# A change to a kernel

A Trainium2 kernel in raw Bass. Each change is traced through the code before it is run; then its result is given, and at the end why.

## The inputs

From the reference program:

~~~python
D_MODEL = 1024
BATCH = 1
SEQ = 512
DEPTH = 2
GRID_W = 64
EPS = 1e-6
Q_BLOCK = 128
ROPE_THETA = 10000.0
NEG_INF = -1e30
N_GROUPS = 4
GROUP_WIDTH = D_MODEL // N_GROUPS
MIX_WIDTH = N_GROUPS * GROUP_WIDTH
D_FF = 256 * ((8 * D_MODEL // 3 + 255) // 256)
NA_HEAD_DIM = 64
NA_HEADS = GROUP_WIDTH // NA_HEAD_DIM
NA_KH = 8
NA_KW = 16
MLA_HEADS = 4
MLA_V = GROUP_WIDTH // MLA_HEADS
MLA_NOPE = 64
MLA_ROPE = 32
MLA_Q_RANK = D_MODEL // 4
MLA_KV_RANK = D_MODEL // 8
DIFF_HEADS = 4
DIFF_V = GROUP_WIDTH // DIFF_HEADS
DIFF_QK = DIFF_V // 2
GQA_HEADS = 4
GQA_KV_HEADS = 2
GQA_DIM = GROUP_WIDTH // GQA_HEADS
T5_BUCKETS = 32
T5_MAX_DIST = 128
A_IN = 3 * NA_HEADS * NA_HEAD_DIM
B_IN = MLA_Q_RANK + MLA_KV_RANK + MLA_ROPE
C_IN = 3 * DIFF_HEADS * DIFF_V
D_IN = (GQA_HEADS + 2 * GQA_KV_HEADS) * GQA_DIM
IN_WIDTH = A_IN + B_IN + C_IN + D_IN
IN_SPLITS = [A_IN, A_IN + B_IN, A_IN + B_IN + C_IN]
DEPTH_2 = 1
D_MIX = D_MODEL
D_GROUP = D_MIX // 4
HEAD_DIM = 64
def setup_inputs(seed=0):
    out = dict(first_inputs(seed))
    for name, value in second_inputs(seed + 1).items():
        if name != "x":
            out[name + "_2"] = value
    return out
def setup_inputs(seed=0):
    import zlib
    import numpy as np
    out = dict(_drawn_inputs(seed))
    spreads = {}
    factors = {'na_q_norm': 2.801,
     'na_k_norm': 3.006,
     'mla_q_lat_norm': 3.06,
     'mla_q_norm': 3.273,
     'mla_k_norm': 2.911,
     'diff_q_norm': 3.804,
     'diff_k_norm': 3.815,
     'gqa_q_norm': 3.039,
     'b_forget_2': 46.28,
     'rwkv_w2_2': 8.0,
     'rwkv_a0_2': 4.501,
     'rwkv_a2_2': 4.441,
     'rwkv_ln_g_2': 5.867,
     'rwkv_ln_b_2': 8.0,
     'lru_conv_b_2': 4.053,
     'lru_b_a_2': 64.0,
     'lru_b_x_2': 50.524}
    for name, (base, spread) in spreads.items():
        noise = np.random.default_rng([zlib.crc32(name.encode()), seed]).standard_normal(out[name].shape)
        drawn = base * np.exp(spread * noise) if base else spread * noise
        out[name] = jnp.asarray(drawn.astype(out[name].dtype))
    for name, factor in factors.items():
        out[name] = (out[name] * factor).astype(out[name].dtype)
    return out
~~~

## The kernel

This version passes the check below. Parts that the changes do not touch are left out, as marked.

~~~python
from contextlib import ExitStack
import numpy as np
import concourse.bass as bass
from concourse import mybir
F32 = mybir.dt.float32
F32R = mybir.dt.float32r
ALU = mybir.AluOpType
ACT = mybir.ActivationFunctionType
AX = mybir.AxisListType
P = 128
D = 1024
S = 512
# ... lines 13 to 18 left out
KD = D // P
KF = F // P
T = S // P
HEADS = 4
HD = G // HEADS
NA_KH, NA_KW = 8, 16
NOPE, ROPE = 64, 32
QKD = NOPE + ROPE
Q_RANK, KV_RANK = D // 4, D // 8
DQK = HD // 2
# ... lines 29 to 38 left out
PW = 256
# ... lines 40 to 42 left out
N_FFN = 2 * N_HALF
IN_BLOCKS = [[(NA_QK, 2 * PW)], [(GQ_QK, 2 * PW)], [(C_Q, B_IN)], [(DF_QK, 2 * PW)], [(NA_V, PW), (DF_V, PW)]]
IN_WIDTH = [sum(w for _, w in pieces) for pieces in IN_BLOCKS]
assert sum(IN_WIDTH) == IN_W and G == PW == Q_RANK and max(IN_WIDTH) == 2 * PW
N_IN = 2 * len(IN_BLOCKS)
N_PROJ = N_IN * T
N_COPY = len(IN_BLOCKS) * T
KB = KD // 2
PAN_IN = N_FFN
PAN_LAT = PAN_IN + N_IN
PAN_OUT = PAN_LAT + 1
PAN_FFN2 = PAN_OUT + D // PW
N_PAN = PAN_FFN2 + N_FFN
assert KH % 2 and KD % 2 == 0
# ... lines 57 to 64 left out
for _name, _n in (("mla_q_norm", QKD), ("mla_k_norm", QKD), ("gqa_q_norm", HD), ("gqa_k_norm", HD),
                  ("diff_lambda", 4 * DQK), ("lambda_init", 1), ("one_less_init", 1)):
    ROWS[_name] = sum(n for _, n in ROWS.values()), _n
N_ROWS = sum(n for _, n in ROWS.values())
SEGS = [(NA_QK, 0, 8, HD), (C_Q, 8, 1, Q_RANK), (C_Q + Q_RANK, 9, 1, KV_RANK), (DF_QK, 10, 16, DQK),
# ... lines 70 to 73 left out
def attention_pairs():
    tiles = range(T)
    na, mla = ([(m, i, (h, h + 1)) for h in (0, 2) for i in tiles] for m in ("na", "mla"))
    gqa = [("gqa", i, (h, h + 2)) for h in (0, 1) for i in tiles]
    diff = [("diff", i, (2 * h, 2 * h + 1)) for h in range(HEADS) for i in tiles]
    pairs = list(na)
    for n in range(2 * T):
        pairs += [diff[n], gqa[n]]
    rest, last = diff[2 * T:], list(mla)
# ... lines 83 to 86 left out
PAIRS = attention_pairs()
N_P = len(PAIRS)
DIFF = [p for p, x in enumerate(PAIRS) if x[0] == "diff"]
MIXERS = ["na", "gqa", "diff", "mla"]
MIX_AT = {"na": 0, "mla": 1, "diff": 2, "gqa": 3}
TILE_END = {m: [max(p for p, x in enumerate(PAIRS) if x[0:2] == (m, i)) for i in range(T)] for m in MIXERS}
FIRST = {m: min(p for p, x in enumerate(PAIRS) if x[0] == m) for m in MIXERS}
RING = 3
TURN_LAG, MIX_LAG = 2, 3
OUT_SPLIT = N_P - 3
GN_ROOT, GN_SCALE, GN_TURN = MIX_LAG + 1, MIX_LAG + 2, MIX_LAG + 4
GROUPS = {"na": SEGS[0:1], "gqa": SEGS[4:5], "lat": SEGS[1:3], "diff": SEGS[3:4]}
# ... lines 99 to 112 stand in the diff
N_TURNED = len(TURNS)
TURN_FREED = {"up": "up", "na": "turn", "lat": "turn", "diff": "turn", "gqa": "turn", "mla": "turn"}
N_TP = sum(TURN_FREED.get(k) == "turn" for k, _, _ in TURNS)
TURNS_BY_STEP = {}
for _n, (_, _, _at) in enumerate(TURNS):
# ... lines 118 to 124 stand in the diff
    return k if rest == 0 and 0 <= k < n else None
def turn_at(kind, j):
    return [x[0:2] for x in TURNS].index((kind, j))
def turns_freed(n):
    kinds = [TURN_FREED.get(k, "y") for k, _, _ in TURNS[0:n + 1]]
    return kinds[n], kinds.count(kinds[n])
def turn_bank(n):
    kind, j, _ = TURNS[n]
    return {"na": j % 2, "lat": j % 2, "diff": j % 2, "y diff": 1 - j, "y mla": 1 - j}.get(kind, 1)
# ... lines 134 to 157 left out
IN2_STEPS = [(n, kind, at, t) for n, (kind, at) in enumerate(IN2_KINDS)
             for t in range({"tok": T, "lora": 1}.get(kind, 2))]
# ... lines 160 to 164 left out
LORA_STEP = next(m for m, x in enumerate(IN2_STEPS) if x[1] == "lora")
def in2_step(kind, at, t=1):
    return next(m for m, x in enumerate(IN2_STEPS) if x[1:] == (kind, at, t))
# ... lines 168 to 199 left out
def at_layer(l, per_layer, n):
    return l * per_layer + n
# ... lines 202 to 207 left out
def build_program(nc, A, out):
    ctx = ExitStack()
    with ctx:
# ... lines 211 to 221 left out
        h_hi = sb("h_hi", [P, KD, S], F32R)
        h_lo_at = place[0]
        h_lo = sb("h_lo", [P, KD, S], F32R)
# ... lines 225 to 262 left out
        total = sb("total", [P, 8])
        share = sb("share", [P, 8])
        ratio = sb("ratio", [P, 1])
        lam = sb("lam", [P, 4])
        junk = sb("junk", [P, G])
        gain_rope = sb("gain_rope", [P, 2, T, 2 * ROPE])
        rope_ms = sb("rope_ms", [P, T])
        proj = wide[:, 0:T * IN_W].rearrange("p (t n) -> p t n", t=T)
        x_tok = wide[:, 0:T * D].rearrange("p (t n) -> p t n", t=T)
        qk_T = work[:, :].rearrange("p (j s) -> p j s", j=KF)
        DF_T, GQ_T, MQ_T, LAT_T, NA_T = 0, 4, 16, 16, 18
        assert LAT_T * S >= 4 * PAN and NA_T + 4 == KF
        def mk_tile(l):
            return 8 + 4 * (slot(l, PAN_OUT) == 0)
        lat_T = [qk_T[:, LAT_T, :], qk_T[:, LAT_T + 1, :], wide[:, T * IN_W:T * IN_W + S]]
        mix_rows = mixed[:, :, :, :].rearrange("p a t n -> p (a t n)").rearrange("p (j s) -> p j s", j=4)
        silu, hid_full = probs, probsT
        x_gain = mix_rows[:, 0:2, :]
        sq_sum, rstd = mix_rows[:, 2, :], mix_rows[:, 3, :]
        sq_row, diag = probs, probsT[:, 0, :]
        sq_next, sq_next_row = rstd, probsT
# ... lines 284 to 292 left out
        assert KEY_ROPE + T * ROPE <= KF * S
# ... lines 294 to 298 left out
        banks = ctx.enter_context(nc.psum_tensor("bank", [P, 8 * S], F32))
        bank = [banks[:, b * S:(b + 1) * S] for b in range(8)]
# ... lines 301 to 310 left out
        def value_half(mixer, h):
            return {"na": h % 2, "diff": h // 2 % 2, "gqa": h // 2, "mla": 1}[mixer] * HD
        def pair_probs(p):
            if p % RING == 2:
                return late_hi if p < FIRST["diff"] else qk_T[:, KF - 2:KF]
# ... lines 316 to 318 left out
        def mix_of(mixer):
            if mixer == "gqa":
                return spare_hi[:, 2:4].rearrange("p a s -> p (a s)").rearrange("p (t n) -> p t n", t=T)
            return mixed[:, mixer == "diff"]
        def mix_gain(mixer, j):
            return col("diff_subln") if mixer == "diff" else col(mixer + "_beta", j)
# ... lines 325 to 365 left out
        y_split = sem("y_split")
        y_free = sem("y_free")
# ... lines 368 to 373 left out
        proj_copied = sem("proj_copied")
# ... lines 375 to 389 left out
        probs_ready = sem("probs_ready")
# ... lines 391 to 398 left out
        out_done = sem("out_done")
# ... lines 400 to 543 left out
        def parts(at, k, n, a=0):
            return [w[:, at, a:a + k * n].rearrange("p (k n) -> p k n", k=k) for w in (w_hi, w_lo)]
# ... lines 546 to 549 left out
        def slot(l, i):
            return at_layer(l, N_PAN, i) % 2
# ... lines 552 to 565 left out
        def _(sp):
# ... lines 567 to 572 left out
            def take(l, i, more=0):
                sp.wait_ge(split_ready[slot(l, i)], used(l, i, more) + 1)
# ... lines 575 to 580 left out
            def load_down(l, f, i, half, d, more=0):
                take(l, i, more)
                w = w_down[f][l].rearrange("(k p) n -> p k n", p=P)
                for a, b in ((0, KH // 2), (KH // 2, KH)):
                    sp.dma_start(raw[:, slot(l, i), a * P:b * P].rearrange("p (k n) -> p k n", k=b - a),
                                 w[:, half * KH + a:half * KH + b, bass.ds(d * P, P)]).then_inc(raw_loaded[slot(l, i)], 16)
            def load_columns(l, i, w, pieces, k0=0, kn=KD):
# ... lines 588 to 591 left out
                for a, m in pieces:
                    step = kn // 2 if len(pieces) == 1 else kn
                    for k in range(0, kn, step):
                        sp.dma_start(to[:, k:k + step, o:o + m], k_rows(w, l)[:, k0 + k:k0 + k + step, a:a + m])\
                            .then_inc(raw_loaded[slot(l, i)], 16)
# ... lines 597 to 615 left out
            for l in range(DEPTH):
# ... lines 617 to 621 left out
                sp.dma_start(uq, k_rows(A["mla_w_uq"], l)).then_inc(raw_loaded[slot(l, PAN_LAT)], 16)
                sp.dma_start(ukv, A["mla_w_ukv"][l]).then_inc(raw_loaded[slot(l, PAN_LAT)], 16)
# ... lines 624 to 665 left out
        def _(pe):
# ... lines 667 to 684 left out
            def spread_roots(n, both):
                pe.wait_ge(diag_ready, n + 1)
                for b, d in ((MISC + 1, diag), (MISC, diag_in)) if both else ((MISC + 1, diag),):
                    for t in range(T):
                        cut = slice(t * P, (t + 1) * P)
# ... lines 690 to 705 left out
            def split(l, i, more=0):
                pe.wait_ge(split_ready[slot(l, i)], used(l, i, more) + 2)
            def gate_up(l, i, b, g, more=0, ready=None, between=None):
                split(l, i, more)
                pe.wait_ge(pair_free, g + 1)
                for j in range(2):
                    last = product(bank[2 * b + j][:, :], w_parts(slot(l, i), KD, P, slice(None), j * D), h_parts(), KD,
                                   ready if j == 0 else None)
                    if j == 0 and between is not None:
                        between()
                last.then_inc(gate_up_done, 1)
            def first_gate_up():
# ... lines 718 to 720 left out
                product(bank[0][:, :], w_parts(0, KD, P, slice(None)), h_parts(), KD, 0)
                split(0, 0)
                pe.wait_ge(x_copied_dve, 1)
                product(bank[1][:, :], w_parts(0, KD, P, slice(None), D), h_parts(), KD).then_inc(gate_up_done, 1)
# ... lines 725 to 727 left out
            def down(l, i, b, d, hid_count, more=0):
                split(l, i, more)
                pe.wait_ge(down_added, d + 1)
                product(bank[MIXED + b][:, :], w_parts(slot(l, i), KH, P, slice(None)),
                        [lambda k, x=x: x[:, k, :] for x in (hid_hi, hid_lo)], KH, hid=hid_count).then_inc(down_done, 1)
            def ffn(l, f):
                c = 0 if f == 1 else 2
                for half in range(2):
                    first, g = ffn_first(f, half), hid_at(l, f, half)
                    if half == 0:
# ... lines 738 to 742 left out
                        spread_roots(q, next_ is not None)
# ... lines 744 to 753 left out
            def project(l):
                for n in range(N_IN):
                    i, w, (block, part) = PAN_IN + n, IN_WIDTH[n // 2], divmod(n, 2)
                    for t in range(T):
                        if n == NA_TURN_PANEL + t // 2:
                            turn(l, t)
                        if n == LAT_TURN_PANEL + t // 2:
# ... lines 761 to 766 stand in the diff
                        product(bank[t][:, 0:w], h_parts(slice(t * P, (t + 1) * P), part * KB),
                                w_parts(slot(l, i), KB, w, slice(None)), KB,
                                operand(l, 1) + part * KB if block == 0 and t == 0 else None,
                                begin=(part == 0), end=(part == 1)).then_inc(proj_done, 1)
                        if m == 2:
                            sums_of_squares(norm_at(l, MIX_NORM))
            def turn(l, n):
                kind, t, _ = TURNS[n]
                behind = turn_behind(n)
                if behind is not None:
                    freed, count = turns_freed(behind)
                    pe.wait_ge({"turn": turn_copied, "up": up_copied, "y": y_split}[freed],
                               at_layer(l, {"turn": N_TP, "up": 2 * T, "y": 2 * len(MIXERS)}[freed], count))
                if kind in ("y diff", "y mla") and turn_bank(n) == 0:
                    pe.wait_ge(mix_taken, at_layer(l, N_P, N_P))
                b = bank[MISC + turn_bank(n)]
                if kind == "up":
                    latents_up(l, b, *divmod(t, 2)).then_inc(turned, 1)
                    return
                if kind in GROUPS:
                    order = list(GROUPS).index(kind)
                    pe.wait_ge(prepared, at_layer(l, (len(GROUPS) + 2) * T, order * T + t + 1))
                    a, m = GROUPS[kind][0][0], {"lat": 3, "gqa": 3}.get(kind, 4)
                    parts = [proj[:, t, a + j * P:a + (j + 1) * P] for j in range(m)]
                elif kind == "mla":
                    pe.wait_ge(prepared, at_layer(l, (len(GROUPS) + 2) * T, len(GROUPS) * T + t + 1))
                    a = (MQ_AT, MK_AT)[t % 2]
                    parts = [proj[:, t // 2, a + h * QKD:a + (h + 1) * QKD] for h in range(HEADS)]
                else:
                    mixer = MIXERS.index(kind[2:])
                    pe.wait_ge(gn_scaled, at_layer(l, len(MIXERS), mixer + 1))
                    parts = [mix_of(kind[2:])[:, i, t * P:(t + 1) * P] for i in range(T)]
                for j, part in enumerate(parts):
                    last = pe.transpose(b[0:part.shape[1], j * P:(j + 1) * P], part, ident[:, :])
                last.then_inc(turned, 1)
            def latents_up(l, b, t, j):
                if t == 0 and j == 0:
                    pe.wait_ge(raw_loaded[slot(l, PAN_LAT)], (used(l, PAN_LAT) + 1) * 32)
                    pe.wait_ge(turn_copied, at_layer(l, N_TP, turns_freed(turn_at("diff", T - 1))[1]))
# ... lines 806 to 808 left out
                for k in range(2):
                    last = pe.matmul(b[:, 0:HEADS * QKD], lat_T[k][:, t * P:(t + 1) * P], uq[:, k, :],
                                     start=(k == 0), stop=(k == 1))
                return last
            def operands(l, mixer, h, i):
                cut = slice(i * P, (i + 1) * P)
                if mixer == "na":
                    q, k, b, n = NA_T + h // 2, NA_T + 2 + h // 2, h % 2 * HD, HD
                elif mixer == "diff":
                    q, k, b, n = DF_T + h // 4, DF_T + 2 + h // 4, h % 4 * DQK, DQK
                elif mixer == "gqa":
                    q, k, b, n = GQ_T + h % 2, GQ_T + 2, h // 2 * HD, HD
                else:
                    q, k, b, n = MQ_T + h, mk_tile(l) + h, 0, QKD
                return qk_T[b:b + n, q, cut], qk_T[b:b + n, k, :]
            def values(mixer, h, t):
                a = {"na": NA_V + h // 2 * P, "diff": DF_V + h // 4 * P, "gqa": GQ_V, "mla": KV_AT + h * P}[mixer]
                return proj[:, t, a + value_half(mixer, h):a + value_half(mixer, h) + HD]
            def weigh(to, share, value, begin, end):
                for half in range(2):
# ... lines 829 to 837 stand in the diff
                            pe.wait_ge(probs_ready, at_layer(l, 2 * N_P, 2 * (p - 1)))
                        if p == FIRST[mixer]:
                            last = turn_at(mixer, 2 * T - 1 if mixer == "mla" else T - 1)
                            pe.wait_ge(turn_copied, at_layer(l, N_TP, turns_freed(last)[1]))
                        for j, h in enumerate(heads):
                            q, k = operands(l, mixer, h, i)
                            pe.matmul(bank[SCORE + 2 * (p % 2) + j], q, k, start=True, stop=True).then_inc(scores_done, 1)
                    p = step - TURN_LAG
                    if 0 <= p < N_P:
                        single = PAIRS[p][0] == "diff"
                        if single:
                            pe.wait_ge(pair_ready, at_layer(l, len(DIFF), DIFF.index(p) + 1))
                        else:
                            pe.wait_ge(probs_ready, at_layer(l, 2 * N_P, 2 * (p + 1)))
                        if p:
                            pe.wait_ge(probsT_ready, at_layer(l, N_P, p))
# ... lines 854 to 859 left out
                    if 0 <= p < N_P:
                        pe.wait_ge(probsT_ready, at_layer(l, N_P, p + 1))
                        if p:
                            pe.wait_ge(mix_taken, at_layer(l, N_P, p))
                        else:
                            pe.wait_ge(turn_copied, at_layer(l, N_TP, turns_freed(turn_at("diff", T - 1))[1]))
                        mixer, i, heads = PAIRS[p]
                        for j in (1,) if mixer == "diff" else (0, 1):
                            for t in range(T):
                                o = j * P + value_half(mixer, heads[j])
                                last = weigh(bank[PAIR_MIXED][:, o:o + HD], pair_probsT(p)[:, j, t * P:(t + 1) * P],
                                             values(mixer, heads[j], t), t == 0, t == T - 1)
# ... lines 872 to 905 stand in the diff
                    if d % 2 == 0:
                        split(l, PAN_OUT + d // 2)
                    pe.wait_ge(out_added, at_layer(l, KD, d - 3))
                    products(d, range(KD), True, True)
            def out2_product(d, ks, terms, begin=False, end=False):
                i = slot(DEPTH, PAN2_OUT + d * P // PW)
                hi, lo = parts(i, KD, PW)
                cut = slice(d % 2 * P, (d % 2 + 1) * P)
                for k in ks:
                    for w, h in [((hi, h_hi), (hi, h_lo), (lo, h_hi))[n] for n in terms]:
                        last = pe.matmul(out2_bank(d), w[:, k, cut], h[:, k, :], start=begin and k == ks[0] and h is h_hi and w is hi,
                                         stop=end and k == ks[-1] and w is lo)
                return last
            for l in range(DEPTH):
# ... lines 920 to 926 stand in the diff
                    if t == 0:
                        split(DEPTH, n)
                    if m == PE_BESIDE["gates"][0]:
                        pe.wait_ge(small_loaded, 16 * 10)
                    if m >= 4:
                        if m - 4 in IN2_TOK:
                            pe.wait_ge(in2_tok, IN2_TOK.index(m - 4) + 1)
                        else:
                            pe.wait_ge(in2_feat, IN2_FEAT.index(m - 4) + 1)
                    ready = OPERAND_2 if m == 0 else None
                    if kind == "tok":
                        last = product(bank[m % 4][:, 0:G], h_parts(slice(t * P, (t + 1) * P)),
                                       w_parts(slot(DEPTH, n), KD, G, slice(None)), KD, ready)
                    else:
                        last = product(bank[m % 4][:, :], w_parts(slot(DEPTH, n), KD, P if kind == "lora" else G,
                                                                  slice(t * P, (t + 1) * P)), h_parts(), KD, ready)
# ... lines 943 to 948 left out
            def turn_tokens(n, parts, b):
                for j, part in enumerate(parts):
                    last = pe.transpose(bank[b][:, j * P:(j + 1) * P], part, ident[:, :])
                last.then_inc(turn2, 1)
            def lru_gate_products(ct):
# ... lines 954 to 957 left out
                for g, name in enumerate(("w_a", "w_x")):
                    for par in range(2):
                        rows_ = slice(par * HD, (par + 1) * HD)
# ... lines 961 to 963 left out
            def rwkv_rates(ct):
# ... lines 965 to 969 left out
                cut = slice(ct * P, (ct + 1) * P)
                for g in range(2):
                    rows_ = slice(g * RW_LORA, (g + 1) * RW_LORA)
                    last = pe.matmul(bank[MISC + g][:, :], small("lora_w")[rows_, cut], rw_lora[rows_, :],
# ... lines 974 to 1009 left out
            def fox():
                pe.wait_ge(in2_tok, len(IN2_TOK))
                pe.wait_ge(in2_feat, len(IN2_FEAT))
                for step in range(N_FOX + 3):
                    u = step
                    if u < N_FOX:
                        pair, i = FOX_UNITS[u]
                        n, cut = (i + 1) * P, slice(i * P, (i + 1) * P)
# ... lines 1018 to 1050 left out
            def stick():
                for step in range(N_STICK + 2):
# ... lines 1053 to 1093 left out
                    if step in (1, 2):
                        j = step - 1
                        pe.wait_ge(gated, 1)
                        if j:
                            pe.wait_ge(y_split, at_layer(DEPTH, 2 * len(MIXERS), 1))
# ... lines 1099 to 1101 left out
            def rwkv_turn(m):
                t, second = divmod(m, 2)
                cut = slice(t * P, (t + 1) * P)
# ... lines 1105 to 1110 left out
            def rwkv_pairs(e, right, b):
                for ci in range(2):
                    for pair in range(2):
                        for half in range(2):
                            t0 = (2 * e + ci) * P + half * HD
                            cut, rows_ = slice(t0, t0 + HD), slice(half * HD, (half + 1) * HD)
# ... lines 1117 to 1251 left out
            early, late = [0, 1, 2, 3, 6, 7], [4, 5]
            pe.wait_ge(lru_done, 2)
            pe.wait_ge(y_split, at_layer(DEPTH, 2 * len(MIXERS), 4))
            pe.wait_ge(hi_ready[slot(DEPTH, PAN2_OUT)], used(DEPTH, PAN2_OUT) + 1)
# ... lines 1256 to 1263 left out
            pe.wait_ge(y_split, at_layer(DEPTH, 2 * len(MIXERS), 6))
# ... lines 1265 to 1274 left out
            def turn_out(half):
                pe.wait_ge(y_scaled, (half + 1) * KD // 2)
                for t in range(T):
# ... lines 1278 to 1280 left out
                    if half and b in OUT_BANKS[0]:
                        pe.wait_ge(y_copied[0], OUT_BANKS[0].index(b) + 1)
# ... lines 1283 to 1289 left out
        def _(act):
            def split(l, i, n, more=0):
                at = slot(l, i)
                act.wait_ge(raw_loaded[at], (used(l, i, more) + 1) * 32)
                act.copy(w_hi[:, at, 0:n], raw[:, at, 0:n]).then_inc(hi_ready[at], 1)
# ... lines 1295 to 1303 left out
            def first_part(first, k, x):
                act.wait_ge(gain_ready, first + k + 1)
                act.copy(h_hi[:, k, :], x).then_inc(h_hi_ready, 1)
# ... lines 1307 to 1313 left out
            def norm_root(n, next_=None):
                act.preload_act_table_set("natural_log_exp_and_others")
                act.wait_ge(mean_ready, n + 1)
                inverse_root((rstd_tok if next_ is None else rstd_x)[:, :], mean_sq[:, :]).then_inc(rstd_ready, 1)
# ... lines 1318 to 1323 left out
            def hid_part(g, b, at):
                act.wait_ge(hid_whole, g + 1)
                act.copy(hid_hi_flat[:, at], hid_full[:, b, :]).then_inc(hid_hi_ready, 1)
# ... lines 1327 to 1332 left out
            def ffn(l, f):
                for half in range(2):
# ... lines 1335 to 1338 left out
                    def tile(j, i, next_):
                        at = bass.ds(i * (2 * S) + j * S, S) if i is not None else slice(j * S, (j + 1) * S)
                        turn_ = 0 if i is None else i * 2
                        more = 0 if i is None else i
# ... lines 1343 to 1375 left out
            def project(l):
                norm_root(norm_at(l, MIX_NORM))
                act.drain()
                for n in range(N_IN):
                    block, part = divmod(n, 2)
                    for t in range(T):
                        if n == NA_TURN_PANEL + t // 2:
                            turn_copy(l, t)
                        if n == LAT_TURN_PANEL + t // 2:
                            turn_copy(l, T + t)
                    for g in GROUPS:
# ... lines 1387 to 1392 stand in the diff
                            last = act.activation(proj[:, t, a:a + w], bank[t][:, o:o + w], ACT.Copy, scale=rstd_tok[:, t:t + 1])
                            o += w
                        last.then_inc(proj_copied, 1)
                    if n + 2 < N_IN:
                        act.wait_ge(proj_done, at_layer(l, N_PROJ, (n + 1) * T))
                        split(l, PAN_IN + n + 2, KB * IN_WIDTH[(n + 2) // 2])
                    for g in GROUPS:
                        if n == GROUP_PANEL[g]:
                            squares(l, g)
            def out_splits(l, first, done, count, after, finish):
                for c in range(2, D // PW + (2 if after is None else 1)):
                    if c < D // PW or after is not None:
                        act.wait_ge(done, count + (c - 1) * (PW // P))
                        split(l, first + c if c < D // PW else after + c - D // PW, PAN)
                    for j in range(PW // P):
                        finish((c - 2) * (PW // P) + j)
            def ffn2_operand(l):
                for k in range(KD):
                    if k < KD - 1:
                        act.wait_ge(y_free, at_layer(l, KD - 1, k + 1))
                    else:
                        act.wait_ge(out_done, at_layer(l, KD, KD))
# ... lines 1415 to 1419 left out
            def squares(l, g):
                order = list(GROUPS).index(g)
# ... lines 1422 to 1427 left out
            def seg_roots(l, g):
                order = list(GROUPS).index(g)
                act.wait_ge(seg_mean, at_layer(l, len(GROUPS), order + 1))
                inverse_root(group_of(seg_rs, g), group_of(seg_ms, g)).then_inc(seg_root, 1)
            def turn_copy(l, n):
                kind, t, _ = TURNS[n]
                act.wait_ge(turned, at_layer(l, N_TURNED, n + 1))
                whole = bank[MISC + turn_bank(n)]
                if kind == "up":
                    t, j = divmod(t, 2)
                    a, w = ((MQ_AT, HEADS * QKD), (KV_AT, HEADS * P))[j]
                    act.copy(proj[:, t, a:a + w], whole[:, 0:w])
                    if t >= 2:
                        act.wait_ge(lat_summed, at_layer(l, T, t - 1))
                    x, to = whole[:, 0:w], lat_squares(t, j)
                    if j:
                        x = x.rearrange("p (h n) -> p h n", h=HEADS)[:, :, 0:NOPE]
                        to = to.rearrange("p (h n) -> p h n", h=HEADS)
                    act.activation(to, x, ACT.Square).then_inc(up_copied, 1)
                    return
                b = whole[:, :].rearrange("p (j s) -> p j s", j=4)
                cut = slice(t * P, (t + 1) * P)
                if kind == "lat":
                    for j in range(2):
                        act.activation(lat_T[j][:, cut], b[:, j, :], ACT.Copy, scale=col("mla_q_lat_norm", j))
                    last = act.activation(lat_T[2][:, cut], b[:, 2, :], ACT.Copy, scale=col("mla_kv_lat_norm"))
                elif kind == "gqa":
                    last = act.copy(qk_T[:, GQ_T:GQ_T + 3, cut], b[:, 0:3, :])
                elif kind == "mla":
                    o = mk_tile(l) if t % 2 else MQ_T
                    last = act.activation(qk_T[0:QKD, o:o + HEADS, t // 2 * P:(t // 2 + 1) * P], b[0:QKD], ACT.Copy,
                                          scale=col(("mla_q_col", "mla_k_col")[t % 2])[0:QKD])
                else:
                    o = NA_T if kind == "na" else DF_T
                    act.activation(qk_T[:, o:o + 2, cut], b[:, 0:2, :], ACT.Copy, scale=col(kind + "_q_norm"))
                    last = act.activation(qk_T[:, o + 2:o + 4, cut], b[:, 2:4, :], ACT.Copy, scale=col(kind + "_k_norm"))
                last.then_inc(turn_copied, 1)
            def attention(l):
                act.wait_ge(lam_dots, at_layer(l, 1, 1))
                act.activation(lam[:, 0:2], lam[:, 0:2], ACT.Exp).then_inc(lam_exps, 1)
                for step in range(N_STEPS + 3):
                    for n in TURNS_BY_STEP.get(step - 1, []):
                        if TURNS[n][0] in TURN_FREED:
                            turn_copy(l, n)
# ... lines 1472 to 1474 left out
                    if 0 <= p < N_P:
                        act.wait_ge(probs_turned, at_layer(l, N_P, p + 1))
                        if p >= 2:
                            act.wait_ge(mix_done, at_layer(l, N_P, p - 1))
                        if PAIRS[p][0] == "diff":
                            last = act.copy(pair_probsT(p)[:, 1, :], bank[PAIR_TURNED + 1])
                        else:
                            last = act.copy(pair_probsT(p), two_banks(PAIR_TURNED))
                        last.then_inc(probsT_ready, 1)
                    p = step
                    if p < N_P:
                        turned_score = -1.0 if PAIRS[p][0] in ("na", "diff") else 1.0
                        for j in range(2):
                            act.wait_ge(max_ready, at_layer(l, 2 * N_P, 2 * p + j + 1))
                            act.activation(pair_probs(p)[:, j, :], bank[SCORE + 2 * (p % 2) + j], ACT.Exp,
                                           bias=top[:, p % 2, j:j + 1], scale=turned_score,
                                           accum_out=total[:, 2 * (p % 4) + j:2 * (p % 4) + j + 1]).then_inc(probs_ready, 1)
                    if step == UP + 2 * T:
                        act.nop().then_inc(hi_ready[slot(l, PAN_LAT)], 1)
                    if step == ML_ROOT:
                        act.wait_ge(lat_mean, at_layer(l, 1, 1))
                        inverse_root(lat_rs[:, :, :], lat_ms[:, :, :]).then_inc(lat_root, 1)
                    for n, mixer in enumerate(MIXERS):
                        if step == TILE_END[mixer][-1] + GN_ROOT:
                            act.wait_ge(gn_mean, at_layer(l, len(MIXERS), n + 1))
                            heads = slice(0, HEADS if mixer == "diff" else 1)
                            inverse_root(mix_rs[:, n % 2, :, heads], mix_ms[:, n % 2, :, heads]).then_inc(gn_root, 1)
                    if step == OUT_SPLIT:
                        split(l, PAN_OUT, PAN)
                    if step == N_STEPS:
                        act.wait_ge(scores_done, at_layer(l, 2 * N_P, 2 * N_P))
                        split(l, PAN_OUT + 1, PAN)
            def y_first_part(l, n):
                mixer, j = TURNS[n][0][2:], TURNS[n][1]
                act.wait_ge(turned, at_layer(l, N_TURNED, n + 1))
                act.activation(h_hi[:, 2 * MIX_AT[mixer] + j, :], bank[MISC + turn_bank(n)], ACT.Copy,
# ... lines 1511 to 1514 left out
            def first_hi(k):
                act.wait_ge(x_turned, k + 1)
                act.activation(h_hi[:, k, :], bank[k][:, :], ACT.Copy, scale=first_gain[:, k:k + 1]).then_inc(h_hi_ready, 1)
            def first_copy(k):
                act.wait_ge(h_ready, k + 1)
                act.copy(xT[:, k, :], bank[k][:, :]).then_inc(x_copied_act, 1)
# ... lines 1521 to 1525 left out
            act.copy(w_hi[:, 0, 0:D], raw[:, 0, 0:D]).then_inc(first_gate_hi, 1)
# ... lines 1527 to 1531 left out
            act.copy(w_hi[:, 0, D:PAN], raw[:, 0, D:PAN]).then_inc(hi_ready[0], 1)
# ... lines 1533 to 1554 left out
            def project2():
                norm_root(norm_at(DEPTH - 1, NEXT_NORM), DEPTH - 1)
                act.wait_ge(diag_ready, spread_at(DEPTH - 1, NEXT_NORM) + 1)
                for m, (n, kind, at, t) in enumerate(IN2_STEPS):
# ... lines 1559 to 1567 left out
                    if kind == "feat" and at == SG_T and t == 1:
                        act.wait_ge(in2_feat, IN2_FEAT.index(m) + 1)
# ... lines 1570 to 1601 left out
            def lru_first_parts():
                for ct in range(2):
                    act.wait_ge(lru_done, ct + 1)
                    act.copy(h_hi[:, 6 + ct, :], lru_y[:, ct, :]).then_inc(lru_hi, 1)
# ... lines 1606 to 1638 left out
            def fox():
                for step in range(N_FOX + 3):
                    u = step - 2
                    if 0 <= u < N_FOX:
# ... lines 1643 to 1646 left out
                        act.copy(fox_pT[u % 2][:, :, 0:n], two_banks(4)[:, :, 0:n]).then_inc(fox_T, 1)
# ... lines 1648 to 1659 left out
                    if 0 <= m < 2 * T:
# ... lines 1661 to 1664 left out
                        act.copy(y[:, t, :], bank[7][:, G:2 * G]).then_inc(turn2_copied, 1)
            def stick():
                for step in range(N_STICK + 2):
# ... lines 1668 to 1684 left out
                    if step in (1, 2):
                        act.wait_ge(turn2, TURN2_FOX + step)
                        act.copy(h_hi[:, step - 1, :], bank[7][:, :]).then_inc(y_hi_ready, 1)
            def stick_first_parts():
                for pair in range(2):
                    act.wait_ge(sb_taken, pair + 1)
                    act.copy(h_hi[:, 2 + pair, :], sb_gated[:, pair, :]).then_inc(y_hi_ready, 1)
            def out_first_parts():
                for j in range(2):
                    act.wait_ge(turn2, TURN2_OUT + j + 1)
                    act.copy(h_hi[:, 4 + j, :], bank[MISC + j][:, :]).then_inc(y_hi_ready, 1)
# ... lines 1696 to 1708 left out
            def rwkv():
                for e in range(2):
                    act.wait_ge(fromv_done, e + 1)
                    act.copy(from_v[:, e, :], bank[MISC + e][:, :]).then_inc(fromv_ready, 1)
                for v in range(1, LEVELS):
                    for e in range(2):
                        act.wait_ge(level_u[e], v + 1)
                        act.copy(level_U[:, e, :], bank[LEVEL_U[e]][:, :]).then_inc(level_u_ready[e], 1)
# ... lines 1717 to 1744 left out
        def _(dve):
# ... lines 1746 to 1753 left out
            def split(l, i, n, more=0):
                at = slot(l, i)
                dve.wait_ge(hi_ready[at], used(l, i, more) + 1)
                dve.tensor_tensor(w_lo[:, at, 0:n], raw[:, at, 0:n], w_hi[:, at, 0:n].bitcast(F32), ALU.subtract)\
                    .then_inc(split_ready[at], 1)
# ... lines 1759 to 1761 left out
            def second_part(first, k, x):
                dve.wait_ge(h_hi_ready, first + k + 1)
                dve.tensor_tensor(h_lo[:, k, :], x, h_hi[:, k, :].bitcast(F32), ALU.subtract).then_inc(h_ready, 1)
# ... lines 1765 to 2005 left out
            def mla_key_rope(l):
                dve.wait_ge(proj_copied, at_layer(l, N_COPY, N_COPY))
# ... lines 2008 to 2045 left out
            def prepare(l, step):
# ... lines 2047 to 2054 left out
                if step == UP + 2 * T + 1:
                    dve.wait_ge(hi_ready[slot(l, PAN_LAT)], used(l, PAN_LAT) + 1)
                    dve.nop().then_inc(split_ready[slot(l, PAN_LAT)], 1)
# ... lines 2058 to 2065 left out
            def subtract_maps(l, p):
                a = 2 * (p % 4)
                dve.wait_ge(probs_ready, at_layer(l, 2 * N_P, 2 * (p + 1)))
# ... lines 2069 to 2076 left out
            def maxima(l, p):
                mixer, i, heads = PAIRS[p]
                if mixer in ("gqa", "mla"):
                    dve.wait_ge(scores_done, at_layer(l, 2 * N_P, 2 * (p + 1)))
# ... lines 2081 to 2083 left out
                for j, h in enumerate(heads):
                    dve.wait_ge(scores_done, at_layer(l, 2 * N_P, 2 * p + j + 1))
# ... lines 2086 to 2088 left out
            def take_mixed(l, p):
# ... lines 2090 to 2093 left out
                if mixer == "diff":
                    h, half = heads[0] // 2, value_half(mixer, heads[0])
                    dve.wait_ge(mix_done, at_layer(l, N_P, p + 1))
# ... lines 2097 to 2101 left out
                dve.wait_ge(mix_done, at_layer(l, N_P, p + 1))
# ... lines 2103 to 2110 left out
            def mix_sums(n, mixer, i):
# ... lines 2112 to 2119 left out
                if i == T - 1:
                    dve.drain()
                    parts = HEADS if mixer == "diff" else 1
                    mean_square(ms[:, :, 0:parts], G // parts).then_inc(gn_mean, 1)
# ... lines 2124 to 2129 left out
            def y_second_part(l, n):
                mixer, j = TURNS[n][0][2:], TURNS[n][1]
                k = 2 * MIX_AT[mixer] + j
                dve.wait_ge(y_hi_ready, at_layer(l, 2 * len(MIXERS), 2 * MIXERS.index(mixer) + j + 1))
                dve.scalar_tensor_tensor(h_lo[:, k, :], bank[MISC + turn_bank(n)], mix_gain(mixer, j),
                                         h_hi[:, k, :].bitcast(F32), ALU.mult, ALU.subtract).then_inc(y_split, 1)
            def attention(l):
                dve.wait_ge(bias_ready, at_layer(l, 1, 1))
                for step in range(N_STEPS + 3):
# ... lines 2139 to 2158 left out
                    for n, mixer in enumerate(MIXERS):
# ... lines 2160 to 2166 left out
                        if i == 0:
                            dve.wait_ge(gn_root, at_layer(l, len(MIXERS), n + 1))
# ... lines 2169 to 2176 left out
            def mix_out(l):
                def add(d):
                    dve.wait_ge(out_done, at_layer(l, KD, d + 1))
                    dve.tensor_tensor(xT[:, d, :], xT[:, d, :], bank[d % 4][:, :], ALU.add).then_inc(out_added, 1)
                    dve.drain()
                    gained(operand(l, 2), d, x_gains[:, d, :], col("ffn2_norm", d))
                def part(k):
                    second_part(operand(l, 2), k, x_gains[:, k, :])
                n = norm_at(l, FFN2_NORM)
                for d in range(KD - 1):
                    add(d)
                    if d in (1, 3):
                        split(l, PAN_OUT + 2 + d // 2, PAN)
                        add_square(n, d - 1)
                        add_square(n, d)
                    if d == 5:
                        split(l, PAN_FFN2, PAN)
                    if d in (4, 5):
                        add_square(n, d)
                for k in range(KD - 2):
                    part(k)
                add(KD - 1)
                part(KD - 2)
                add_square(n, KD - 2)
                part(KD - 1)
                add_square(n, KD - 1)
                split(l, PAN_FFN2 + 1, PAN)
                dve.drain()
                dve.nop().then_inc(x_ready, 1)
# ... lines 2206 to 2281 left out
            def turned_part(j, k, b):
                n = {0: 0, 4: 4}[k] + j
                dve.wait_ge(y_hi_ready, at_layer(DEPTH, 2 * len(MIXERS), n + 1))
                dve.tensor_tensor(h_lo[:, k + j, :], bank[b][:, :], h_hi[:, k + j, :].bitcast(F32), ALU.subtract)\
                    .then_inc(y_split, 1)
            def stick_second_part(pair):
                dve.wait_ge(y_hi_ready, at_layer(DEPTH, 2 * len(MIXERS), 2 + pair + 1))
                dve.tensor_tensor(h_lo[:, 2 + pair, :], sb_gated[:, pair, :], h_hi[:, 2 + pair, :].bitcast(F32), ALU.subtract)\
                    .then_inc(y_split, 1)
# ... lines 2291 to 2601 left out
def small_tables():
# ... lines 2603 to 2607 left out
    parts = {"levels": np.concatenate(levels, 1), "strict_T": s < t, "incl_T": s <= t, "eye": s == t,
# ... lines 2609 to 2684 left out
~~~

## The check

Each version is built for the chip and then run in the instruction-level simulator with its race detector on. The run must end, and the outputs must be finite and agree with the reference within bounds. A version can fail by a data race, a semaphore race, a deadlock, NaN or inf, wrong values, a read of memory that it has not written, or a refusal by the build. The simulator fills memory that was never written with NaN and refuses most reads of bytes that still belong to an earlier tile.

## Change 1, to the kernel above

~~~diff
--- before.py
+++ after.py
@@ -99,14 +99,16 @@
 GROUP_PANEL = {"na": 1, "gqa": 3, "lat": 5, "diff": 7}
 NA_TURN_PANEL = GROUP_PANEL["na"] + 4
 LAT_TURN_PANEL = GROUP_PANEL["lat"] + 3
+DIFF_TURN_PANEL = GROUP_PANEL["diff"] + 2
+assert DIFF_TURN_PANEL == N_IN - 1
 GQ_TURN = 2
 UP = GQ_TURN + T
 ML_SUM = UP + 2
 ML_ROOT = ML_SUM + 2 * T
-ML_SCALE = ML_ROOT
+ML_SCALE = ML_ROOT + 1
 ML_TURN = ML_SCALE + 1
 TURNS = ([("na", t, None) for t in range(T)] + [("lat", t, None) for t in range(T)] +
-         [("diff", t, t // 2) for t in range(T)] + [("gqa", t, GQ_TURN + t) for t in range(T)] +
+         [("diff", t, None) for t in range(T)] + [("gqa", t, GQ_TURN + t) for t in range(T)] +
          [("up", m, UP + m) for m in range(2 * T)] + [("mla", m, ML_TURN + m) for m in range(2 * T)] +
          [("y " + m, j, TILE_END[m][-1] + GN_TURN + j) for m in MIXERS for j in range(2)])
 TURNS.sort(key=lambda x: -1 if x[2] is None else x[2])
@@ -118,7 +120,7 @@
     TURNS_BY_STEP.setdefault(_at, []).append(_n)
 N_STEPS = TILE_END["mla"][-1] + GN_TURN
 assert GQ_TURN + T <= FIRST["gqa"] and ML_TURN + 2 * T <= FIRST["mla"] and FIRST["diff"] > 2
-assert all(len(x) == (2 if TURNS[x[0]][0] == "diff" else 1) for at, x in TURNS_BY_STEP.items() if at is not None)
+assert all(len(x) == 1 for at, x in TURNS_BY_STEP.items() if at is not None)
 assert TILE_END["na"][-1] + GN_TURN + 1 < FIRST["mla"] + MIX_LAG
 def nth(step, first, every, n):
     k, rest = divmod(step - first, every)
@@ -761,6 +763,9 @@
                             turn(l, T + t)
                     split(l, i)
                     for t in range(T):
+                        if n == DIFF_TURN_PANEL and t in (1, 3):
+                            turn(l, 2 * T + t - 1)
+                            turn(l, 2 * T + t)
                         m = n * T + t
                         if part == 0 and block:
                             pe.wait_ge(proj_copied, at_layer(l, N_COPY, (block - 1) * T + t + 1))
@@ -829,9 +834,33 @@
                     last = pe.matmul(to[half * HD:(half + 1) * HD], share[:, half * HD:(half + 1) * HD], value, start=begin, stop=end)
                 return last
             def attention(l):
-                pe.wait_ge(proj_copied, at_layer(l, N_COPY, N_COPY))
+                early = [2 * MIX_AT[m] + j for m in MIXERS[:-1] for j in range(2)]
+                late = [2 * MIX_AT[MIXERS[-1]] + j for j in range(2)]
+                def products(d, ks, begin, end):
+                    hi, lo = parts(slot(l, PAN_OUT + d * P // PW), KD, PW)
+                    cut = slice(d * P % PW, d * P % PW + P)
+                    for k in ks:
+                        if d < 4:
+                            y = MIXERS.index(next(m for m in MIXERS if MIX_AT[m] == k // 2))
+                            pe.wait_ge(y_split, at_layer(l, 2 * len(MIXERS), 2 * y + k % 2 + 1))
+                        for w, h in ((hi, h_hi), (hi, h_lo), (lo, h_hi)):
+                            last = pe.matmul(bank[d % 4], w[:, k, cut], h[:, k, :], start=(begin and k == ks[0] and w is hi and h is h_hi),
+                                             stop=(end and k == ks[-1] and w is lo))
+                        if d == KD - 1 and k < KD - 1:
+                            last.then_inc(y_free, 1)
+                    if end:
+                        last.then_inc(out_done, 1)
                 for step in range(N_STEPS):
                     p = step
+                    if p < 2:
+                        pe.wait_ge(proj_copied, at_layer(l, N_COPY, N_COPY - 2 * (1 - p)))
+                    if p == N_P + 1:
+                        pe.wait_ge(probs_ready, at_layer(l, 2 * N_P, 2 * (N_P - 1)))
+                        split(l, PAN_OUT)
+                        products(0, early, True, False)
+                    if p == N_P + 2:
+                        pe.wait_ge(probs_ready, at_layer(l, 2 * N_P, 2 * N_P))
+                        products(1, early[0:3], True, False)
                     if p < N_P:
                         mixer, i, heads = PAIRS[p]
                         if p >= 2:
@@ -872,34 +901,15 @@
                         last.then_inc(mix_done, 1)
                     for n in TURNS_BY_STEP.get(step, []):
                         turn(l, n)
-            def mix_out(l):
-                early = [2 * MIX_AT[m] + j for m in MIXERS[:-1] for j in range(2)]
-                late = [2 * MIX_AT[MIXERS[-1]] + j for j in range(2)]
-                def products(d, ks, begin, end):
-                    hi, lo = parts(slot(l, PAN_OUT + d * P // PW), KD, PW)
-                    cut = slice(d * P % PW, d * P % PW + P)
-                    for k in ks:
-                        if d < 4:
-                            y = MIXERS.index(next(m for m in MIXERS if MIX_AT[m] == k // 2))
-                            pe.wait_ge(y_split, at_layer(l, 2 * len(MIXERS), 2 * y + k % 2 + 1))
-                        for w, h in ((hi, h_hi), (hi, h_lo), (lo, h_hi)):
-                            last = pe.matmul(bank[d % 4], w[:, k, cut], h[:, k, :], start=(begin and k == ks[0] and w is hi and h is h_hi),
-                                             stop=(end and k == ks[-1] and w is lo))
-                        if d == KD - 1 and k < KD - 1:
-                            last.then_inc(y_free, 1)
-                    if end:
-                        last.then_inc(out_done, 1)
-                pe.wait_ge(probs_ready, at_layer(l, 2 * N_P, 2 * N_P))
-                split(l, PAN_OUT)
-                for d in range(2):
-                    products(d, early, True, False)
+                products(1, early[3:], False, False)
+                split(l, PAN_OUT + 1)
+                products(2, early, True, False)
                 for n in TURNS_BY_STEP[N_STEPS] + TURNS_BY_STEP[N_STEPS + 1]:
                     turn(l, n)
-                split(l, PAN_OUT + 1)
-                products(2, early, True, False)
+                products(3, early[0:3], True, False)
                 for d in range(2):
                     products(d, late, False, True)
-                products(3, early, True, False)
+                products(3, early[3:], False, False)
                 for d in range(2, 4):
                     products(d, late, False, True)
                 for d in range(4, KD):
@@ -920,7 +930,6 @@
                 ffn(l, 1)
                 project(l)
                 attention(l)
-                mix_out(l)
                 ffn(l, 2)
             def project2():
                 for m, (n, kind, at, t) in enumerate(IN2_STEPS):
@@ -1387,6 +1396,9 @@
                         if n == GROUP_PANEL[g] + 1:
                             seg_roots(l, g)
                     for t in range(T) if part else ():
+                        if n == DIFF_TURN_PANEL and t in (1, 3):
+                            turn_copy(l, 2 * T + t - 1)
+                            turn_copy(l, 2 * T + t)
                         act.wait_ge(proj_done, at_layer(l, N_PROJ, n * T + t + 1))
                         o = 0
                         for a, w in IN_BLOCKS[block]:
~~~

### Trace

1. Hunks in order.
 - Constants: adds `DIFF_TURN_PANEL` = 7+2 = 9. `ML_SCALE` becomes `ML_ROOT + 1`. The diff turns get step `None`.
 - The assert on `TURNS_BY_STEP` now wants one turn per step.
 - PE `project`: turns 8 to 11 move into panel 9, before t=1 and t=3 (banks MISC and MISC+1, semaphore `turned`).
 - PE `attention`: the full `proj_copied` wait becomes one wait each for p=0 and p=1. `products` moves in, with calls at steps N_P+1 and N_P+2 (banks 0 and 1, `y_split`, `split_ready`).
 - `mix_out`: dissolved into the tail of `attention`; the later products are split up.
 - Layer loop: `mix_out(l)` removed.
 - ACT `project`: copies turns 8 to 11 in panel 9, t=1 and t=3 (`qk_T` tiles 0 to 3, `turn_copied`).

2. Numbers. T=4, so UP=6, ML_SUM=8, ML_ROOT=16, ML_SCALE=17, ML_TURN=18, and the mla turns take steps 18 to 25. The pairs are 8 na, 16 diff, 8 gqa and 8 mla, so N_P=40. The y na turns fall at 7+7+j = 14 and 15; the y gqa turns at 23+7+j = 30 and 31. Neither meets 6..13 or 18..25. The assert `ML_TURN + 2 * T <= FIRST["mla"]` now needs FIRST["mla"] >= 26; the lines that order the last pairs are left out, so it stays open.

3. Are the turn indices still right? The sort is stable with key -1: na 0..3, lat 4..7, diff 8..11. `2 * T + t - 1` at t=1 is 8, then 9; at t=3 it is 10 and 11. They match, and ACT uses the same numbers. `turns_freed(11)` counts 12, as before.

4. Can panel 9 lock PE against ACT? PE issues lat turns 6 and 7, product t=0, turns 8 and 9, products t=1 and t=2, turns 10 and 11, product t=3. ACT copies 6 and 7, bank 0, turns 8 and 9, banks 1 and 2, turns 10 and 11, bank 3. Turn 10 reuses bank MISC and needs copy 8, which ACT issues without needing product t=3. No cycle appears between these two queues. The DVE lines that give `prepared` 13 to 16 are left out.

5. Do the first scores respect the copies? p=0 waits for `N_COPY - 2` = 18, which covers panel 9's t=0 and t=1, so banks 0 and 1 have been read. p=1 waits for 20, covering banks 2 and 3. This closes.

6. What lies under `qk_T` tiles 0 to 3 during panel 9? `assert LAT_T * S >= 4 * PAN` and the slot choice in `mk_tile` suggest that the first 16 tiles share bytes with weight panels. The allocation is left out. If tiles 0..3 are slot 0 of a weight part, panel 9's slot matters: `PAN_IN` is even and `N_PAN` is even+15, so panel 9 sits in slot 1 for l=0 and in slot 0 for l=1. In layer 1 the ACT copy of turn 8 could then overwrite weights that products t=1..3 still read. That is a possible race, only in layer 1, and resting on an unseen layout.

7. Does step 41 find all its operands? `MIXERS[:-1]` is na, gqa, diff, so `early` = [0, 1, 6, 7, 4, 5]. At `p == N_P + 1`, that is step 41, PE runs `products(0, early, True, False)`. With d=0, every k waits for `y_split`: k=0 needs 1, k=1 needs 2, k=6 needs 3, k=7 needs 4, k=4 needs 5, k=5 needs 6. In layer 0 the base is 0.

8. Who raises `y_split` to 6? `y_second_part` increments it once per turned half, after `y_hi_ready` reaches 2*2+1+1 = 6. That is raised by ACT in `y_first_part`, after `turned` for "y diff" j=1. Can that turn be issued before step 41? `turn_bank` gives `1 - j` = 0 for it, so `turn` executes `pe.wait_ge(mix_taken, at_layer(l, N_P, N_P))`, that is 40 in layer 0.

9. When can `mix_taken` be 40? PE waits for `mix_taken` >= p before weighing pair p, so the count is one per pair. DVE's `take_mixed` first waits for `mix_done` p+1. For p=39 the weighing waits for `probsT_ready` 40, which ACT gives after `probs_turned` 40. PE transposes pair 39 under `p = step - TURN_LAG`, at step 39+2 = 41, below the new block of that step; with MIX_LAG = 3 the weighing belongs to step 42. So "y diff" j=1 can only be turned after work that follows the new product in PE's program.

10. Could that turn stand earlier, at step 40? Then PE would wait at the end of step 40 for 40 units of `mix_taken`, while pair 39 is neither transposed nor weighed. That would stop PE as well, even before the product. Whatever the left-out pair order gives, the turn and the product cannot both be satisfied.

11. Can another increment supply the sixth unit? Within layer 0 the only other y turns are y mla, at `N_STEPS` and `N_STEPS + 1`, and PE issues those after the loop. Layer 0 can reach at most 5: na two, gqa two, diff j=0. The queue gives no escape either: by the Trainium skill's page on TensorE, the partial reorder window only pulls LDWEIGHTS ahead of in-flight MATMULs, and matmuls start in program order.

12. The chain at the stop: PE at step 41 waits for `y_split` 6; DVE waits for `y_hi_ready` 6; that needs `turned` of "y diff" j=1; that turn is behind PE's own wait, as is the transpose of pair 39, which ACT's `probs_turned` 40 also needs. The old `mix_out` began only after every in-loop step and had no such cycle.

13. Remaining places. `products(1, early[0:3])` at step 42 needs only k=0, 1 and 6, so its `y_split` counts are at most 3. Bank 0 is free at step 41, since `probs_ready` 78 covers pair 38; bank 1 waits for 80. In the tail, `products(2, early)` again needs 6, but stands after the loop.

14. Ranking. The wait for the sixth `y_split` blocks PE in layer 0 on every schedule; steps 9 and 10 do not need the left-out pair order. The possible race of step 6 belongs to layer 1 and would not be reached. The forecast is a hang at step 41 of layer 0.

Verdict before the run: it deadlocks (chance of passing: 4 in 100).

### Result

The version deadlocked.

~~~text
DeadlockException: Deadlock detected!
simulate(): machine quiescent with 18 timeline(s) still parked — deadlock:
  Core 0: DVE waits for PE, PE waits for DVE.
  The program has branches, so an instruction said to be still to come may never run.
  Core 0: DVE is stuck at I-13210 (TensorTensor, kernel.py:2122): mix_done (Sem166) is 38 and must be >= 39. PE I-3231 (Matmult, kernel.py:834) would add 1, but comes 31 instructions after I-3197, where PE is stuck; 41 more instructions would add to it.
  Core 0: PE is stuck at I-3197 (Matmult, kernel.py:847): y_split (Sem138) is 4 and must be >= 5. DVE I-13224 (TensorScalarPtr, kernel.py:2146) would add 1, but comes 14 instructions after I-13210, where DVE is stuck; 17 more instructions wo
~~~

## Trying a fix

Steps 7 and 12 found this stop, one unit late: PE's `y_split` 4 against 5 is k=4. DVE's `mix_done` 38 against 39 is pair 38, weighed below the product. Diff halves move behind the loop. Step 6's overwrite, likely in layer 1, is mended by turning after panel 9's products.

~~~diff
--- before.py
+++ after.py
@@ -764,7 +764,4 @@
                     split(l, i)
                     for t in range(T):
-                        if n == DIFF_TURN_PANEL and t in (1, 3):
-                            turn(l, 2 * T + t - 1)
-                            turn(l, 2 * T + t)
                         m = n * T + t
                         if part == 0 and block:
@@ -776,4 +773,7 @@
                         if m == 2:
                             sums_of_squares(norm_at(l, MIX_NORM))
+                    if n == DIFF_TURN_PANEL:
+                        for t in range(T):
+                            turn(l, 2 * T + t)
             def turn(l, n):
                 kind, t, _ = TURNS[n]
@@ -858,5 +858,5 @@
                         pe.wait_ge(probs_ready, at_layer(l, 2 * N_P, 2 * (N_P - 1)))
                         split(l, PAN_OUT)
-                        products(0, early, True, False)
+                        products(0, early[0:4], True, False)
                     if p == N_P + 2:
                         pe.wait_ge(probs_ready, at_layer(l, 2 * N_P, 2 * N_P))
@@ -902,4 +902,5 @@
                     for n in TURNS_BY_STEP.get(step, []):
                         turn(l, n)
+                products(0, early[4:], False, False)
                 products(1, early[3:], False, False)
                 split(l, PAN_OUT + 1)
@@ -1397,7 +1398,4 @@
                             seg_roots(l, g)
                     for t in range(T) if part else ():
-                        if n == DIFF_TURN_PANEL and t in (1, 3):
-                            turn_copy(l, 2 * T + t - 1)
-                            turn_copy(l, 2 * T + t)
                         act.wait_ge(proj_done, at_layer(l, N_PROJ, n * T + t + 1))
                         o = 0
@@ -1406,4 +1404,7 @@
                             o += w
                         last.then_inc(proj_copied, 1)
+                    if n == DIFF_TURN_PANEL:
+                        for t in range(T):
+                            turn_copy(l, 2 * T + t)
                     if n + 2 < N_IN:
                         act.wait_ge(proj_done, at_layer(l, N_PROJ, (n + 1) * T))
~~~

Step 41 now needs `y_split` 4, which the message shows reached; bank 0 resumes without a second start. The diff copies follow `proj_done` for the whole of panel 9, so its weights are no longer needed. The main risk is a hidden second stop: `split(l, PAN_OUT + 1)` now precedes the y mla turns, and the DVE lines that supply it are left out. A pass is more likely than not. Chance of passing: 68 in 100.

The patched version passed the check.

The pass confirms that products cut to `early[0:4]` end the stop; that half cures it, with the diff halves given up at step 41. The moved turns rest on a guess at the left-out allocation, and no run tested them alone. They give up the overlap with products t=1 to 3, also in layer 0, where step 6 sees no clash. The patched version was not run on a chip.

## Why change 1 failed

The deciding rule, from the code: a wait must not precede, on its own queue, the work that the awaited increment depends on. Before the change, `mix_out` did these products after the whole `attention` loop. A chip would hang too: the Trainium skill gives unsatisfiable semaphore waits as a cause of kernel hangs and says that matmuls start in program order.

The trace in hindsight. The forecast of a hang at step 41 of layer 0 was right. Steps 7 and 9 hold and decide it; the cycle through `mix_taken` 40 is real but lies behind the reported one.

Step 12 is false: "PE at step 41 waits for `y_split` 6; DVE waits for `y_hi_ready` 6"; PE waits for 5, and DVE for `mix_done` 39. Step 14 is false: "The wait for the sixth `y_split` blocks PE"; the fifth does. Step 11's bound of 5 counts the unit of diff j=0, which cannot come either: DVE raises it only after its wait for `mix_done` 39.

Step 6 rested on left-out allocation, and the hang kept its possible layer 1 race from being reached. The patched version issues the diff turns after panel 9's products, so it avoids that overlap if the layout is as suspected. No run isolates the race, and neither the deadlock nor the pass settles the doubt.

To carry over. When a consumer is moved earlier on its queue, follow each of its semaphore waits, operand by operand, to the producer, and check that nothing the producer needs is issued later on the consumer's own queue.
